# A change to a kernel

A Trainium2 kernel in raw Bass. Each change is traced through the code before it is run; then its result is given, and at the end why.

## The inputs

From the reference program:

~~~python
D_MODEL = 2048
BATCH = 1
SEQ = 256
DEPTH = 1
HEAD_DIM = 64
NSA_WIDTH = D_MODEL // 2
NSA_HEADS = NSA_WIDTH // HEAD_DIM
NSA_KV_HEADS = NSA_HEADS // 4
NSA_KV_WIDTH = NSA_KV_HEADS * HEAD_DIM
CMP_BLOCK = 32
CMP_STRIDE = 16
CMP_HIDDEN = 4 * HEAD_DIM
SEL_BLOCK = 64
SEL_TOPK = 16
WINDOW = 512
Q_BLOCK = 128
SEL_FORCE = 1.0e4
MLSTM_WIDTH = D_MODEL // 4
MLSTM_HEADS = 4
MLSTM_HEAD_DIM = MLSTM_WIDTH // MLSTM_HEADS
MLSTM_CHUNK = 64
MLSTM_CONV = 4
CONV_CHANNELS = D_MODEL // 4
CONV_WIDTH = 31
MIX_WIDTH = NSA_WIDTH + MLSTM_WIDTH + CONV_CHANNELS
IN_SPLITS = (NSA_WIDTH, NSA_KV_WIDTH, NSA_KV_WIDTH, NSA_KV_WIDTH, NSA_KV_WIDTH, NSA_KV_WIDTH, NSA_KV_WIDTH, 3 * NSA_HEADS, MLSTM_WIDTH, MLSTM_WIDTH, MLSTM_WIDTH, MLSTM_WIDTH, MLSTM_HEADS, MLSTM_HEADS, 2 * CONV_CHANNELS)
IN_WIDTH = sum(IN_SPLITS)
N_GROUPS = 4
EXPERTS_PER_GROUP = 8
N_EXPERTS = N_GROUPS * EXPERTS_PER_GROUP
EXPERT_HIDDEN = D_MODEL // 4
TOP_K_INNER = 2
MOE_BLOCK = 128
NORM_EPS = 1e-6
~~~

The reference program's inputs, by name, type and shape:

~~~text
x: float32 [1, 256, 2048]
attn_norm_g: float32 [1, 2048]
w_in: float32 [1, 2048, 5688]
cmp_pos_k: float32 [1, 32, 64]
cmp_w1_k: float32 [1, 2048, 256]
cmp_w2_k: float32 [1, 256, 64]
cmp_pos_v: float32 [1, 32, 64]
cmp_w1_v: float32 [1, 2048, 256]
cmp_w2_v: float32 [1, 256, 64]
nsa_out_g: float32 [1, 1024]
mlstm_conv_w: float32 [1, 4, 1024]
mlstm_conv_b: float32 [1, 1024]
mlstm_i_bias: float32 [1, 4]
mlstm_f_bias: float32 [1, 4]
mlstm_out_g: float32 [1, 512]
conv_w: float32 [1, 31, 512]
conv_b: float32 [1, 512]
conv_ln_g: float32 [1, 512]
conv_ln_b: float32 [1, 512]
w_out: float32 [1, 2048, 2048]
ffn_norm_g: float32 [1, 2048]
router_w_group: float32 [1, 2048, 4]
router_b_group: float32 [1, 4]
router_w_expert: float32 [1, 2048, 32]
router_b_expert: float32 [1, 4, 8]
expert_w_gate: float32 [1, 32, 2048, 512]
expert_w_up: float32 [1, 32, 2048, 512]
expert_w_down: float32 [1, 32, 512, 2048]
final_norm_g: float32 [2048]
~~~

## The kernel

This version passes the check below. Parts that the changes do not touch are left out, as marked.

~~~python
from contextlib import ExitStack
import concourse.bass as bass
import numpy as np
from concourse import mybir
F32 = mybir.dt.float32
I32 = mybir.dt.int32
ALU = mybir.AluOpType
ACT = mybir.ActivationFunctionType
AX = mybir.AxisListType.X
P = 128
T = 256
TT = T // P
# ... lines 13 to 22 left out
E, EG, EI = 32, 4, 8
SLOTS = 64
RING = 6
CHUNKS = 6
BLOCKS = 9
# ... lines 28 to 32 left out
NV = len(STEP)
# ... lines 34 to 169 left out
def build(nc, x, attn_norm_g, w_in, cmp_pos_k, cmp_w1_k, cmp_w2_k, cmp_pos_v, cmp_w1_v, cmp_w2_v, nsa_out_g,
# ... lines 171 to 173 left out
    with ExitStack() as ctx:
        def sb(name, shape, dt=F32, stack=ctx):
            return stack.enter_context(nc.sbuf_tensor(name, shape, dt))
        def sem(name):
            return ctx.enter_context(nc.semaphore(name))
        PS = ctx.enter_context(nc.psum_tensor("PS", [P, 8, 512], F32))
# ... lines 180 to 183 left out
        ones = sb("ones", [P, P])
        upto = sb("upto", [P, P])
        before = sb("before", [P, P])
        small_c = sb("small_c", [P, 8])
        EPS_C, LN_EPS_C, ONE_C, ZERO_C = (small_c[:, i:i + 1] for i in range(4))
# ... lines 189 to 191 left out
        row_id = sb("row_id", [E, 1])
# ... lines 193 to 250 left out
        sg = sb("sg", [P, 4, SLOTS])
# ... lines 252 to 258 left out
        rank_p = sb("rank_p", [P, TT, NV])
        wgt_p = sb("wgt_p", [P, TT, NV])
        rw_t = sb("rw_t", [E, 2 * TT, P])
        perm = sb("perm", [E, NV])
        sort_k = sb("sort_k", [E, 3, NV])
        order_i = sb("order_i", [1, NV], I32)
# ... lines 265 to 269 left out
        ovt = sb("ovt", [E, 7])
        own = sb("own", [E, 3, BLOCKS])
        blk_f = sb("blk_f", [P, 3 * BLOCKS])
        blk_i = sb("blk_i", [1, 3 * BLOCKS + 1], I32)
# ... lines 274 to 282 left out
        lg_t = sg[:, :, :].rearrange("p a b -> p (a b)")
# ... lines 284 to 349 left out
        pv_done = sem("pv_done")
        o_saved = sem("o_saved")
        den_ready = sem("den_ready")
        cmp_shifted = sem("cmp_shifted")
        cmp_exp = sem("cmp_exp")
        x_again = sem("x_again")
        mo_gated = sem("mo_gated")
        osq_ready = sem("osq_ready")
        oms_done = sem("oms_done")
        oroot = sem("oroot")
        attn_out = sem("attn_out")
        out_done = sem("out_done")
        prod_done = sem("prod_done")
        part_added = sem("part_added")
        mix_summed = sem("mix_summed")
        w_summed = sem("w_summed")
        out_added = sem("out_added")
        ffn_ssq = sem("ffn_ssq")
        ffn_root = sem("ffn_root")
        xn_ready = sem("xn_ready")
        xn_turned = sem("xn_turned")
        xnT_ready = sem("xnT_ready")
        logits_done = sem("logits_done")
        logits_turned = sem("logits_turned")
        logits_saved = sem("logits_saved")
        fold_ready = sem("fold_ready")
        route_max = sem("route_max")
        route_exp = sem("route_exp")
        picks_ready = sem("picks_ready")
        counted = sem("counted")
        ranks_done = sem("ranks_done")
        blocks_step = sem("blocks_step")
        blocks_pe = sem("blocks_pe")
        blocks_ready = sem("blocks_ready")
        roww_ready = sem("roww_ready")
        ffn_summed = sem("ffn_summed")
        slots_ready = sem("slots_ready")
        wgt_ready = sem("wgt_ready")
        sort_turned = sem("sort_turned")
# ... lines 389 to 394 stand in the diff
        g_saved = sem("g_saved")
        w_used = [sem(f"w_used{c}") for c in range(CHUNKS)]
        h_saved = sem("h_saved")
        h_turned_e = sem("h_turned_e")
        silu_done = sem("silu_done")
        hid_ready = sem("hid_ready")
        y_saved_a = sem("y_saved_a")
        y_saved_d = sem("y_saved_d")
        sw_filled = sem("sw_filled")
        sw_saved = sem("sw_saved")
        sc_filled = sem("sc_filled")
        sc_added = sem("sc_added")
        ov_loaded = [sem(f"ov_loaded{c}") for c in range(CHUNKS)]
        ov_step = sem("ov_step")
        ov_sel = sem("ov_sel")
        ov_pe = sem("ov_pe")
        ov_act = sem("ov_act")
        ov_dve = sem("ov_dve")
        ov_end = sem("ov_end")
        ov_left = sem("ov_left")
        fin_ssq = sem("fin_ssq")
        fin_sum = sem("fin_sum")
        fin_rstd = sem("fin_rstd")
        fin_root = sem("fin_root")
        fin_ready = sem("fin_ready")
        fin_scaled = sem("fin_scaled")
        last_loaded = sem("last_loaded")
        last_filled = sem("last_filled")
        last_gained = sem("last_gained")
        stored = sem("stored")
        block = ctx.enter_context(nc.Block())
        w_in_v = w_in[0].rearrange("(k p) n -> p k n", p=P)
        w1_v = {"w1k": cmp_w1_k[0].rearrange("(k p) n -> p k n", p=P),
                "w1v": cmp_w1_v[0].rearrange("(k p) n -> p k n", p=P)}
        wo_heads = w_out[0, 0:1024, :].rearrange("(p g i d) n -> p g d i n", p=2, g=2, i=HPG)
        wo_rest = w_out[0, 1024:2048, :].rearrange("(k p) n -> p k n", p=P)
        ring_flat = ring[:, :, :, :].rearrange("p s k n -> p s (k n)")
        gate_v = expert_w_gate[0].rearrange("e (c p j) n -> e c p (j n)", c=2, j=8)
        up_v = expert_w_up[0].rearrange("e (c p j) n -> e c p (j n)", c=2, j=8)
# ... lines 434 to 458 left out
        for first, _ in OUT_SLOTS:
            slot_total[first] += 16 * OUT_DMAS
            out_at.append(slot_total[first])
        @block.sync
        def _(sp):
# ... lines 464 to 547 left out
            sp.wait_ge(order_ready, 1)
            def overflow():
                sp.wait_ge(blocks_ready, 3)
                wanted = sp.value_load(blk_i[0:1, 3 * BLOCKS:3 * BLOCKS + 1], min_val=0, max_val=BLOCKS)
                with sp.If(wanted > 0):
                    with sp.Fori(0, BLOCKS) as b:
# ... lines 554 to 565 left out
            for n in range(STATIC, E):
                if n == E - 1:
                    overflow()
                e = sp.value_load(order_i[0:1, n:n + 1], min_val=0, max_val=E - 1)
# ... lines 570 to 582 left out
        def _(pool):
            done = [0]
            def step(ins):
                done[0] += 1
                ins.then_inc(const_step, 1)
                pool.wait_ge(const_step, done[0])
# ... lines 589 to 593 left out
            step(pool.memset(ones[:, :], 1.0))
# ... lines 595 to 599 left out
            step(pool.memset(before[:, :], 1.0))
            triangle(before[:, :], -1, 0.0, 1, -1)
# ... lines 602 to 620 left out
            step(pool.iota(row_id[:, :], [[0, 1]], base=0, channel_multiplier=1,
# ... lines 622 to 662 left out
        def _(pe):
            def keep_warm(bank, times, n=14):
                for _ in range(times):
                    pe.matmul(PS[:, bank, 0:n * (EG + E)], ones[:, :],
                              roww[:, 0:n, :].rearrange("p k n -> p (k n)"), start=True, stop=True)
# ... lines 668 to 688 left out
            pe.matmul(PS[:, 0, :], ones[:, :], x1[:, 1, 0:512], start=True, stop=True)
            for k in range(DK):
# ... lines 691 to 695 left out
                if k == 4:
                    pe.wait_ge(rstd_step, 2)
                    pe.wait_ge(hT_even, 2)
                    pe.matmul(PS[:, 4, 0:T], ones[:, :], diag[:, 0, 0:T], start=True, stop=True)\
# ... lines 700 to 715 left out
            def forget_sum():
# ... lines 717 to 719 left out
                pe.matmul(PS[:, 4, 4:8], ones[:, :], ml[:, 3, 0, :], start=True, stop=False)
# ... lines 721 to 734 left out
            def spread_gates():
                pe.wait_ge(diag_ready, 1)
                for t, b in ((0, 4), (1, 7)):
                    mm = pe.matmul(PS[:, b, :], ones[:, :], diag[:, t, :], start=True, stop=True)
# ... lines 739 to 907 left out
            def out_part(v, features, first, last):
# ... lines 909 to 911 left out
                for k in features:
                    if k in (0, 4):
                        pe.wait_ge(attn_out, HPG * (STEPS.index((k // 4, t)) + 1))
                    mm = pe.matmul(PS[:, v, :], mix[:, k, t * P:(t + 1) * P], ring[:, a:b + 1:b - a, k, :],
                                   start=(first and k == features[0]), stop=(last and k == features[-1]))
# ... lines 917 to 992 left out
                    turn_chunk(0)
                if m == 3:
                    route_chunk(1)
                    turn_chunk(2)
                product(m, "t2")
                product(m, "t3")
                if m > 1:
                    route_chunk({2: 0, 3: 2}[m])
                product(m, "s4", range(0, 6))
                if m == 3:
                    turn_chunk(3, (1,))
                product(m, "s4", range(6, 8))
            pe.wait_ge(part_added, 9)
            keep_warm(4, 1, 8)
            turn_chunk(3, (0,))
            keep_warm(4, 1)
            route_chunk(3)
            pe.wait_ge(fold_ready, 1)
            pe.wait_ge(logits_saved, 2)
            for t in range(TT):
                mm = pe.matmul(PS[:, 5, 64 * t:64 * t + EG + E], lg_t[0:64 + EG + E, t * P:(t + 1) * P],
                               fold[0:64 + EG + E, :], start=True, stop=True)
            mm.then_inc(logits_done, 1)
            keep_warm(4, 5)
            pe.wait_ge(picks_ready, 1)
            A = ro[:, 0, :, :]
            pe.matmul(PS[:, 5, 0:E], before[:, :], A[:, 0, :], start=True, stop=True)
            pe.matmul(PS[:, 5, 64:64 + E], ones[:, :], A[:, 0, :], start=True, stop=False)
            pe.matmul(PS[:, 5, 64:64 + E], before[:, :], A[:, 1, :], start=False, stop=True).then_inc(ranks_done, 1)
            for t in range(TT):
                pe.matmul(PS[0:E, 4, 0:1], A[:, t, :], ones[:, 0:1], start=(t == 0), stop=(t == TT - 1))
            for t in range(TT):
                mm = pe.matmul(PS[0:E, 4, 64:64 + E], ones[:, 0:E], A[:, t, :], start=(t == 0), stop=(t == TT - 1))
            mm.then_inc(counted, 1)
            def sort_turn():
                pe.wait_ge(wgt_ready, 1)
                for j, table in enumerate((rank, wgt)):
                    for t in range(TT):
                        mm = pe.transpose(PS[0:E, 5, (2 * j + t) * P:(2 * j + t + 1) * P], table[:, t, :], ident[:, :])
                mm.then_inc(sort_turned, 1)
# ... lines 1033 to 1048 stand in the diff
                if f >= 2:
                    pe.wait_ge(g_saved, n - 1)
                for k in (2 * f, 2 * f + 1):
                    for t in range(TT):
                        mm = pe.matmul(PS[:, 6 + f % 2, (k % 2) * P:(k % 2) * P + rows_of_group(q)], xn[:, t, k, :],
                                       sel[:, t, 0:rows_of_group(q)], start=(t == 0), stop=(t == TT - 1))
                mm.then_inc(g_filled, 1)
            def gate_up(c, part=0, column=0, width=SLOTS, slots=None, bank=0):
                gate_slot, up_slot = (CHUNK_SLOT[c // 2 * 2], CHUNK_SLOT[c // 2 * 2 + 1]) if slots is None else slots
                for j in range(4):
                    x_ = XG[:, part, 4 * c + j, column:column + width]
                    gate = pe.matmul(PS[0:width, bank, :], x_, weight_rows(gate_slot, 4 * (c % 2) + j),
                                     start=(c == 0 and j == 0), stop=(c == 3 and j == 3))
                    up = pe.matmul(PS[64:64 + width, bank, :], x_, weight_rows(up_slot, 4 * (c % 2) + j),
                                   start=(c == 0 and j == 0), stop=(c == 3 and j == 3))
                return gate, up
            def gate_up_small(c, part, column, slots):
                last = []
                for pair in (0, 2):
                    for u in range(2):
                        for j in (pair, pair + 1):
                            r = 64 * u + 32 * (j % 2)
                            mm = pe.matmul(PS[r:r + 32, 0, :], XG[:, part, 4 * c + j, column:column + 32],
                                           weight_rows(slots[u], 4 * (c % 2) + j),
                                           start=(c == 0 and pair == 0), stop=(c == 3 and pair == 2))
                        last.append(mm)
                return last[2:4]
            def hidden_turn(width=SLOTS):
                for k in range(4):
                    h = Hs[:, 256 * (k // 2) + k % 2:256 * (k // 2 + 1):2]
                    if width == 32:
                        mm = pe.matmul(PS[:, 1, k * P:k * P + 64], h, fold4[:, :], start=True, stop=True)
                        continue
                    mm = pe.transpose(PS[:, 1, k * P:(k + 1) * P], h, ident[:, :])
                return mm
            def down(c, width=SLOTS, slot=None):
                slot = CHUNK_SLOT[c] if slot is None else slot
                w = whole(slot).rearrange("p (j n) -> p j n", j=2)
                for j in range(2):
                    k = 2 * (c - 4) + j
# ... lines 1089 to 1250 left out
            def gather_room(q):
                pe.wait_ge(sel_ready, TT * (q + 1))
                pe.wait_ge(sw_saved, q)
                if added_by(added_at(FIRST[q]), 1):
                    pe.wait_ge(sc_added, added_by(added_at(FIRST[q]), 1))
            def gather_all(q):
                gather_room(q)
                for f in range(8):
                    gather(q, f)
            def first_gate_ups(q):
                if q:
                    if FIRST[q] == TWIN:
                        wide = max(s for s in range(TWIN) if WIDTH_AT[s] == SLOTS)
                        pe.wait_ge(y_saved_a, wide + 1)
                        pe.wait_ge(y_saved_d, wide + 1)
                        pe.wait_ge(g_saved, 8 * q + 8)
                        turn_weights(TWIN)
                        twin_gates()
                        gather_room(q + 1)
                        gather(q + 1, 0)
                        gather(q + 1, 1)
                        return
                    left = list(range(4 if q == 1 else 2, 8)) if GATHER_LATE[q - 1] else []
                    if q > 1 and left:
                        gather_room(q)
                    for c in range(4):
                        while left and left[0] < 2 * c + 3:
                            gather(q, left.pop(0))
                        pe.wait_ge(g_saved, 8 * q + 2 * c + 2)
                        if c == 0 and FIRST[q] == TWIN + 1:
                            pe.wait_ge(y_saved_a, TWIN + 1)
                        gate_ups(FIRST[q], c)
                    return
                keep_warm(7, 1, 8)
                pe.wait_ge(sel_ready, TT)
                pe.wait_ge(xn_ready, 4 * TT)
                for f in range(4):
                    gather(0, f)
                for c in range(4):
                    pe.wait_ge(g_saved, 2 * c + 2)
# ... lines 1291 to 1304 stand in the diff
                else:
                    for c in range(4):
                        gate_ups(s, c)
            def next_gather(s):
                q, i = STEP[s]
                if s in (AHEAD, AHEAD + 1):
                    pe.wait_ge(sel_ready, TT * (q + 2))
                    pe.wait_ge(sw_saved, q + 1)
                    pe.wait_ge(sc_added, added_by(added_at(s + 1), 1))
                    for f in range(4 * (s - AHEAD), 4 * (s - AHEAD) + 4):
                        gather(q + 1, f)
                    return
                if i == len(QUADS[q]) - 1 and q + 1 < len(QUADS) and not GATHER_LATE[q]:
                    gather_all(q + 1)
            def overflow():
                wanted = pe.value_load(blk_i[0:1, 3 * BLOCKS:3 * BLOCKS + 1], min_val=0, max_val=BLOCKS)
                with pe.If(wanted > 0):
                    with pe.Fori(0, BLOCKS) as b:
                        with pe.If(wanted > b):
                            pe.wait_ge(ov_sel, b + 1)
                            pe.wait_ge(sc_added, EARLY)
                            pe.wait_ge(sw_saved, len(QUADS) + 1)
                            pe.wait_ge(y_saved_a, NV - 1)
                            pe.wait_ge(y_saved_d, NV - 1)
                            for f in range(8):
                                if f >= 2:
                                    pe.wait_ge(ov_act, b * OV_ACT + (f - 1))
                                for k in (2 * f, 2 * f + 1):
                                    for t in range(TT):
                                        mm = pe.matmul(PS[:, 6 + f % 2, (k % 2) * 256:(k % 2) * 256 + SLOTS],
                                                       xn[:, t, k, :], sel[:, t, 0:SLOTS],
                                                       start=(t == 0), stop=(t == TT - 1))
                                mm.then_inc(ov_pe, 1)
                            for t in range(TT):
                                if t == 0:
                                    pe.wait_ge(ov_act, b * OV_ACT + 7)
                                mm = pe.transpose(PS[:, 6, t * P:(t + 1) * P], selw[:, t, 0:P], ident[:, :])
                            mm.then_inc(ov_pe, 1)
                            pe.wait_ge(ov_act, b * OV_ACT + 8)
                            for c in range(4):
                                pe.wait_ge(ov_loaded[c], b * CHUNK_INC + CHUNK_INC)
                            for c in range(4):
                                _, up = gate_up(c)
                            up.then_inc(ov_pe, 1)
                            pe.wait_ge(ov_act, b * OV_ACT + 10)
                            hidden_turn().then_inc(ov_pe, 1)
                            pe.wait_ge(ov_dve, b * OV_DVE + 1)
                            for c in range(4, 6):
                                pe.wait_ge(ov_loaded[c], b * CHUNK_INC + CHUNK_INC)
                                mm = down(c)
                            mm.then_inc(ov_pe, 1)
                            keep_warm(0, 2)
                            pe.wait_ge(ov_act, b * OV_ACT + 13)
                            for i in range(4):
                                t, cols = i // 2, i % 2
                                if i >= 2:
                                    pe.wait_ge(ov_dve, b * OV_DVE + i)
                                for c in range(2):
                                    mm = pe.matmul(PS[:, OV_BANK[i] + c, :], SW[0:SLOTS, OV_BUF, t * P:(t + 1) * P],
                                                   Y2[0:SLOTS, OV_BUF, (2 * cols + c) * 512:(2 * cols + c + 1) * 512],
                                                   start=True, stop=True)
                                mm.then_inc(ov_pe, 1)
                            pe.wait_ge(ov_end, b + 1)
                            pe.sem_inc(ov_left, 1)
                        with pe.Else():
                            keep_warm(3, 1)
                            pe.sem_inc(ov_pe, OV_PE)
            for s in range(NV):
                if s == STATIC:
                    pe.wait_ge(blocks_ready, 3)
                if s == NV - 1:
                    last_expert(s)
# ... lines 1377 to 1383 stand in the diff
                    turn_weights(s)
                    keep_warm(3, 1)
                    downs(s)
                    continue
                if s == FIRST[1] - 1:
                    gather_room(1)
                    gather(1, 0)
                    gather(1, 1)
                    turned_hidden(s)
                    gather(1, 2)
                    gather(1, 3)
                    downs(s)
                    continue
                turned_hidden(s)
                next_gather(s)
                downs(s)
                if STEP[s][1] == 0 and s != TWIN:
                    turn_weights(s)
                if s == NV - 2:
                    turn_last_weights()
        @block.scalar
        def _(act):
            def load_rows(dst, src, done=par_loaded):
                act.dma_start(dst, src).then_inc(done, 16)
            def at(name, n):
                return prow[PAR[name]:PAR[name] + n, :]
            with nc.allow_non_contiguous_dma(reason="a norm's weights, one column per feature block"):
                load_rows(attn_gc[:, :], attn_norm_g[0].rearrange("(k p) -> p k", p=P), gain_first)
            act_n = [0]
            def step(ins):
                act_n[0] += 1
                ins.then_inc(act_step, 1)
                act.wait_ge(act_step, act_n[0])
            act.wait_ge(consts_ready, 1)
            step(act.activation(st[:, 2:3], EPS_C, ACT.Sqrt, bias=ZERO_C))
            for t in range(TT):
                act.wait_ge(x_loaded[t], 16)
                step(act.activation(hn[:, t, :], x1[:, t, :], ACT.Square, bias=ZERO_C, accum_out=st[:, t:t + 1]))
            act.activation(st[:, 2:4], st[:, 0:2], ACT.Sqrt, bias=EPS_C, scale=1.0 / D).then_inc(rstd_step, 1)
            act.wait_ge(gain_first, 16)
            for k in range(DK):
                if k // 2 % 2:
                    act.wait_ge(h_turned, k // 2 + 1)
                    ins = act.activation(hT[:, k, :], PS[:, 2 + (k // 2) % 6, (k % 2) * T:(k % 2 + 1) * T], ACT.Copy,
                                         scale=attn_gc[:, k:k + 1])
# ... lines 1429 to 1459 left out
            def conv_silu():
                act.wait_ge(mconv_step, 8 * ML_TAPS)
                act.activation(mqk, mqk, ACT.Silu, bias=ZERO_C).then_inc(mconv_out, 1)
            @piece
            def forget_logs():
                act.wait_ge(forget_step, 1)
                act.activation(ml[:, 1, :, :], ml[:, 0, :, :], ACT.Exp, bias=ZERO_C).then_inc(forget_step, 1)
                act.wait_ge(forget_step, 2)
                act.activation(ml[:, 2, :, :], ml[:, 1, :, :], ACT.Ln, bias=ONE_C).then_inc(forget_step, 1)
            @piece
            def ln_std():
                act.wait_ge(ln_step, 3)
                act.activation(pT[:, 0, 0:T], PS[:, 6, 0:T], ACT.Sqrt, bias=LN_EPS_C).then_inc(ln_step, 1)
            @piece
            def conv_result():
                act.wait_ge(ln_step, 5)
                for c in range(CT):
                    act.activation(cacc[:, c, :], cacc[:, c, :], ACT.Silu, bias=par[:, PAR["ln_b"] + c:PAR["ln_b"] + c + 1],
                                   scale=par[:, PAR["ln_g"] + c:PAR["ln_g"] + c + 1]).then_inc(conv_out, 1)
            @piece
            def decays():
                act.wait_ge(gm_ready, 1)
                for h in range(ML_H):
                    act.activation(gmb[:, h, 0, :], gmb[:, h, 0, :], ACT.Exp, bias=ml[:, 7, 0, h:h + 1])\
                        .then_inc(decay_ready, 1)
                    act.activation(gmb[:, h, 1:3, :], gmb[:, h, 1:3, :], ACT.Exp, bias=ml[:, 7, 1, h:h + 1])\
                        .then_inc(decay_ready, 1)
                act.activation(ml[:, 8, :, :], ml[:, 9, :, :], ACT.Exp, bias=ZERO_C).then_inc(decay_ready, 1)
# ... lines 1488 to 1495 left out
            def mlstm_root():
                act.wait_ge(hm_sq, 1)
                act.activation(ml[:, 11, :, :], ml[:, 10, :, :], ACT.Sqrt, bias=EPS_C, scale=1.0 / ML_D)\
# ... lines 1499 to 1517 left out
            def save_unit(u):
# ... lines 1519 to 1527 left out
                elif part == "small":
                    b = b[:, 0:SMALL]
                    step(act.activation(gates[:, i, 0:48], b[:, 0:48], ACT.Sigmoid, bias=ZERO_C))
# ... lines 1531 to 1545 left out
                else:
                    step(act.activation(hid[0:60, 0:256], b[0:60], ACT.Silu, bias=ZERO_C[0:60]))
                    dst, b, f = hid[64:124, 0:256], b[64:124], ACT.Silu
                if f == ACT.Copy:
                    return act.activation(dst, b, f, scale=scale)
                return act.activation(dst, b, f, bias=ZERO_C[0:b.shape[0]] if part != "w1v" else small_c[64:124, 3:4])
# ... lines 1552 to 1564 left out
            def exponents(s, saves):
                p, t = STEPS[s]
                u, w = s % 2, P * (t + 1)
                for i in range(HPG):
                    act.wait_ge(max_ready, HPG * s + i + 1)
                    for g in range(2):
                        for br in range(2):
                            x_ = sc[u][:, g, i, br, 0:w]
                            e = act.activation(x_, x_, ACT.Exp, bias=rs[:, u, 0, g, i, 1 + br:2 + br],
# ... lines 1574 to 1578 left out
                act.activation(sc_c[:, u, :, :, :], sc_c[:, u, :, :, :], ACT.Exp, bias=ZERO_C).then_inc(cmp_exp, 1)
# ... lines 1580 to 1601 left out
            def head_root(s):
                act.wait_ge(oms_done, s + 1)
                act.activation(PS[:, 6 + s % 2, :], PS[:, 6 + s % 2, :], ACT.Sqrt, bias=EPS_C).then_inc(oroot, 1)
# ... lines 1605 to 1616 left out
            act.activation(mo[:, :, :], mo[:, :, :], ACT.Sigmoid, bias=ZERO_C).then_inc(mo_gated, 1)
# ... lines 1618 to 1630 left out
            for v in range(4 * TT):
# ... lines 1632 to 1640 left out
                act.activation(Hs[:, :], x1[:, t, m * 512:(m + 1) * 512], ACT.Square,
                               bias=ZERO_C, accum_out=ssq[:, t, m:m + 1]).then_inc(ffn_ssq, 1)
            act.wait_ge(ffn_summed, 1)
            act.activation(st[:, 8:10], st[:, 6:8], ACT.Sqrt, bias=EPS_C, scale=1.0 / D).then_inc(ffn_root, 1)
# ... lines 1645 to 1650 left out
            act.activation(rt[:, 10, :], rt[:, 9, :], ACT.Exp, bias=ZERO_C).then_inc(route_exp, 1)
            act.activation(ro[:, 7, :, 0:EG], ro[:, 6, :, 0:EG], ACT.Exp, bias=ZERO_C).then_inc(route_exp, 1)
# ... lines 1653 to 1669 left out
            def twin_gated():
                act.wait_ge(w_used[2], TWIN + 1)
                act.activation(Hs[:, :], PS[:, 0, :], ACT.Silu, bias=ZERO_C).then_inc(silu_done, 1)
            def gated(s):
# ... lines 1674 to 1676 left out
                act.activation(sg[:, :, 0:WIDTH_AT[s]], HT[:, :, 0:WIDTH_AT[s]], ACT.Silu, bias=ZERO_C)\
# ... lines 1678 to 1693 left out
                    mm.then_inc(y_saved_a, 1)
                    return
                act.activation(Y2[r:r + WIDTH_AT[s], buf, 0:1024],
                               PS[0:WIDTH_AT[s], 2:4, :].rearrange("p a b -> p (a b)"), ACT.Copy).then_inc(y_saved_a, 1)
            def weights(q):
                act.wait_ge(sw_filled, q + 1)
                rows = rows_of_group(q)
                act.activation(SW[0:rows, q % 2, :], PS[0:rows, 6, 0:T], ACT.Copy).then_inc(sw_saved, 1)
            def gathered(q, steps=range(8)):
                for f in steps:
                    act.wait_ge(g_filled, 8 * q + f + 1)
                    save_gather(q, f)
            def overflow():
                act.wait_ge(blocks_ready, 3)
                wanted = act.value_load(blk_i[0:1, 3 * BLOCKS:3 * BLOCKS + 1], min_val=0, max_val=BLOCKS)
                with act.If(wanted > 0):
                    with act.Fori(0, BLOCKS) as b:
                        with act.If(wanted > b):
                            for f in range(8):
                                act.wait_ge(ov_pe, b * OV_PE + (f + 1))
                                save_overflow(f)
                            act.wait_ge(ov_pe, b * OV_PE + 9)
                            act.activation(SW[0:64, OV_BUF, :], PS[0:64, 6, 0:T], ACT.Copy).then_inc(ov_act, 1)
                            act.wait_ge(ov_pe, b * OV_PE + 10)
                            act.activation(Hs[:, :], PS[:, 0, :], ACT.Copy).then_inc(ov_act, 1)
                            act.wait_ge(ov_pe, b * OV_PE + 11)
                            act.activation(sg[:, :, :], HT[:, :, 0:SLOTS], ACT.Silu, bias=ZERO_C).then_inc(ov_act, 1)
                            act.wait_ge(ov_pe, b * OV_PE + 12)
                            for half in range(2):
                                act.activation(Y2[0:64, OV_BUF, 1024 * half:1024 * (half + 1)],
                                               PS[64 * half:64 * half + 64, 2:4, :].rearrange("p a b -> p (a b)"),
                                               ACT.Copy).then_inc(ov_act, 1)
                            act.wait_ge(ov_end, b + 1)
                            act.sem_inc(ov_left, 1)
                        with act.Else():
                            act.sem_inc(ov_act, OV_ACT)
            for s in range(NV):
                q, i = STEP[s]
                if s == NV - 1:
# ... lines 1733 to 1738 stand in the diff
                    gathered(q + 1, range(2))
                    result(s)
                    gathered(q + 1, range(2, 8))
                    continue
                hidden(s)
                if s == FIRST[1] - 1:
                    gathered(1, range(2))
                    gated(s)
                    gathered(1, range(2, 4))
                    result(s)
                    gathered(1, range(4, 8))
                    continue
                gated(s)
                if s == 0:
                    weights(0)
                last = i == len(QUADS[q]) - 1 and q + 1 < len(QUADS)
                if s in (AHEAD, AHEAD + 1):
                    gathered(q + 1, range(4 * (s - AHEAD), 4 * (s - AHEAD) + 4))
                elif last and not GATHER_LATE[q]:
                    gathered(q + 1)
                if s == NV - 1:
                    last_result(0)
                    continue
                result(s)
                if i == 0 and q:
                    weights(q)
                if s == NV - 2:
                    act.wait_ge(sw_filled, len(QUADS) + 1)
                    act.activation(last_sw, PS[:, 6, 0:T], ACT.Copy).then_inc(sw_saved, 1)
                if last and GATHER_LATE[q]:
                    gathered(q + 1)
            step(act.activation(st[:, 12:13], EPS_C, ACT.Sqrt, bias=ZERO_C))
            square = XG[:, :, :, :].rearrange("p a k n -> p (a k n)")
            def last_square(n, src, total):
                act.activation(square[:, 1024 * n:1024 * (n + 1)], src, ACT.Square, bias=ZERO_C, accum_out=total)\
                    .then_inc(fin_ssq, 1)
            def last_root(t):
                act.wait_ge(fin_ssq, 3 + t)
                act.wait_ge(fin_sum, 1)
                act.activation(st[:, 12 + t:13 + t], ssq[:, t, 1:2], ACT.Sqrt, bias=st[:, 10 + t:11 + t], scale=1.0 / D)\
# ... lines 1779 to 1794 left out
        def _(dve):
            dve_n = [0]
            def step(ins):
                dve_n[0] += 1
                ins.then_inc(dve_step, 1)
                dve.wait_ge(dve_step, dve_n[0])
# ... lines 1801 to 1837 left out
            for j in range(TAPS):
                for c in range(CT):
# ... lines 1840 to 1842 left out
                    else:
                        dve.wait_ge(conv_step, CT * (j - 1) + c + 1)
                        ins = dve.scalar_tensor_tensor(out=cacc[:, c, :], in0=src, scalar=w, in1=cacc[:, c, :],
                                                       op0=ALU.mult, op1=ALU.add)
                    ins.then_inc(conv_step, 1)
            def key_taps(first, last):
                for j in range(first, last):
                    for c in range(8):
# ... lines 1851 to 1854 left out
                        else:
                            dve.wait_ge(mconv_step, 8 * (j - 1) + c + 1)
                            ins = dve.scalar_tensor_tensor(out=mqk[:, c, :], in0=src, scalar=w, in1=mqk[:, c, :],
# ... lines 1858 to 1883 left out
            for t in range(TT):
                ins = dve.tensor_tensor(diag[:, t, :].rearrange("p (h s) -> p h s", h=ML_H),
# ... lines 1886 to 1900 left out
            for b, name in enumerate(("pos_k", "pos_v")):
                pos = par[:, PAR[name]:PAR[name] + CMP_J].unsqueeze(2).broadcast_to([P, CMP_J, 60])
                ins = dve.tensor_tensor(blk[:, b, :, :], blk[:, b, :, :], pos, ALU.add)
# ... lines 1904 to 2075 left out
            for m in (1, 2, 3):
# ... lines 2077 to 2085 left out
                for t in range(TT):
                    ins = dve.tensor_tensor(quarters[:, t, :, :], of[1].unsqueeze(1).broadcast_to([P, 2, 256]),
# ... lines 2088 to 2152 left out
            def add_scattered(n):
# ... lines 2154 to 2157 left out
                first = not added_by_part(n, t, cols)
                if first:
# ... lines 2160 to 2165 left out
                if first:
# ... lines 2167 to 2176 left out
            def select(q):
                table = rank_p if q else rank
                for t in range(TT):
                    for v, col, n, w in runs(q):
                        ins = dve.tensor_tensor(
# ... lines 2182 to 2188 left out
            def weigh(q):
                table = wgt_p if q else wgt
                dve.wait_ge(sel_ready, TT * (q + 1))
                for t in range(TT):
                    for v, col, n, w in runs(q):
                        ins = dve.tensor_tensor(
                            selw[:, t, col:col + n * w].rearrange("p (a b) -> p a b", a=n),
                            selw[:, t, col:col + n * w].rearrange("p (a b) -> p a b", a=n),
                            table[:, t, v:v + n].unsqueeze(2).broadcast_to([P, n, w]), ALU.mult)
                ins.then_inc(selw_ready, 1)
            dve.wait_ge(slots_ready, 1)
            select(0)
            made = [0]
            def listed(ins):
                made[0] += 1
                ins.then_inc(blocks_step, 1)
                dve.wait_ge(blocks_step, made[0])
            n_tok, more, first, end, key, place, cap = (ovt[:, i:i + 1] for i in range(7))
            dve.wait_ge(counted, 1)
            dve.wait_ge(slots_ready, 2)
            count_c, count_r = PS[0:E, 4, 0:1], PS[0:E, 4, 64:64 + E]
            dyn = E - STATIC
            step(dve.scalar_tensor_tensor(out=key, in0=count_c, scalar=SORT_MUL, in1=SORT_TIE, op0=ALU.mult, op1=ALU.add))
            step(dve.scalar_tensor_tensor(out=sort_k[:, 0, 0:E], in0=count_r, scalar=32.0, in1=countdown[0:E, :],
                                          op0=ALU.mult, op1=ALU.add))
            step(dve.tensor_scalar(sort_k[:, 1, 0:dyn], sort_k[:, 0, 0:dyn], key, None, ALU.is_gt))
            step(dve.tensor_reduce(place, sort_k[:, 1, 0:dyn], AX, ALU.add))
            step(dve.tensor_tensor(place, place, SORT_ADD, ALU.add))
            step(dve.tensor_scalar(perm[:, :], rank_at[:, :], place, None, ALU.is_equal))
            step(dve.tensor_tensor(sort_k[:, 2, :], perm[:, :], width_at[:, :], ALU.mult))
            step(dve.tensor_reduce(cap, sort_k[:, 2, :], AX, ALU.add))
            listed(dve.tensor_tensor(n_tok, count_c, cap, ALU.subtract))
            listed(dve.tensor_scalar(more, n_tok, 0.0, None, ALU.is_gt))
            for r in (1, 2):
                listed(dve.scalar_tensor_tensor(out=more, in0=n_tok, scalar=float(r * SLOTS), in1=more,
                                                op0=ALU.is_gt, op1=ALU.add))
            dve.wait_ge(route_exp, 2)
            step(dve.tensor_reduce(rt[:, 3, :], ro[:, 7, :, 0:EG], AX, ALU.add))
            step(dve.reciprocal(rt[:, 4, :], rt[:, 3, :]))
            step(dve.tensor_scalar(rt[:, 5, :], rt[:, 10, :], 1.0, None, ALU.add))
            step(dve.reciprocal(rt[:, 6, :], rt[:, 5, :]))
            step(dve.tensor_tensor(rt[:, 7, :], rt[:, 4, :], rt[:, 6, :], ALU.mult))
            step(dve.tensor_tensor(rt[:, 8, :], rt[:, 7, :], rt[:, 10, :], ALU.mult))
            step(dve.tensor_tensor(ro[:, 5, :, :], one1, wide(7, E), ALU.mult))
            step(dve.tensor_tensor(ro[:, 10, :, :], one2, wide(8, E), ALU.mult))
            dve.tensor_tensor(wgt[:, :, :], ro[:, 5, :, :], ro[:, 10, :, :], ALU.add).then_inc(wgt_ready, 1)
            dve.wait_ge(wgt_ready, 1)
# ... lines 2236 to 2249 stand in the diff
                                            op0=ALU.is_lt, op1=ALU.mult))
            listed(dve.tensor_scalar(own[:, 1, :], number, first, float(SLOTS), ALU.subtract, ALU.mult))
            listed(dve.tensor_scalar(own[:, 1, :], own[:, 1, :], cap, 1.0, ALU.add, ALU.add))
# ... lines 2253 to 2263 stand in the diff
                wanted = dve.value_load(blk_i[0:1, 3 * BLOCKS:3 * BLOCKS + 1], min_val=0, max_val=BLOCKS)
                with dve.If(wanted > 0):
                    with dve.Fori(0, BLOCKS) as b:
                        with dve.If(wanted > b):
                            e = dve.value_load(blk_i[0:1, bass.ds(b, 1)], min_val=0, max_val=E - 1)
                            for t in range(TT):
                                dve.scalar_tensor_tensor(out=sel[:, t, 0:SLOTS], in0=slot_id[:, :],
                                                         scalar=blk_f[:, bass.ds(b + BLOCKS, 1)],
                                                         in1=rank[:, t, bass.ds(e, 1)].broadcast_to([P, SLOTS]),
                                                         op0=ALU.add, op1=ALU.is_equal).then_inc(ov_step, 1)
                            dve.wait_ge(ov_step, b * (TT + 1) + TT)
                            for t in range(TT):
                                ins = dve.tensor_tensor(selw[:, t, 0:SLOTS], sel[:, t, 0:SLOTS],
                                                        wgt[:, t, bass.ds(e, 1)].broadcast_to([P, SLOTS]), ALU.mult)
                            ins.then_inc(ov_step, 1)
                            dve.wait_ge(ov_step, b * (TT + 1) + TT + 1)
                            dve.tensor_tensor(sel[:, :, 0:SLOTS], sel[:, :, 0:SLOTS],
                                              st[:, 8:10].unsqueeze(2).broadcast_to([P, TT, SLOTS]), ALU.mult)\
                                .then_inc(ov_sel, 1)
                            dve.wait_ge(ov_act, b * OV_ACT + 11)
                            dve.tensor_tensor(hTe[:, :, 0:SLOTS], HT[:, :, SLOTS:2 * SLOTS], sg[:, :, :], ALU.mult)\
                                .then_inc(ov_dve, 1)
                            for i in range(4):
                                dve.wait_ge(ov_pe, b * OV_PE + (13 + i))
                                y = x1[:, i // 2, (i % 2) * 1024:(i % 2 + 1) * 1024]
                                dve.tensor_tensor(y, PS[:, OV_BANK[i]:OV_BANK[i] + 2, :].rearrange("p a b -> p (a b)"), y,
                                                  ALU.add).then_inc(ov_dve, 1)
                            dve.wait_ge(ov_dve, b * OV_DVE + OV_DVE)
                            dve.sem_inc(ov_end, 1)
                        with dve.Else():
                            dve.sem_inc(ov_dve, OV_DVE)
                            dve.sem_inc(ov_sel, 1)
                            dve.sem_inc(ov_step, TT + 1)
                            dve.sem_inc(ov_end, 1)
            def last_result(half):
                dve.wait_ge(w_used[4 + half], NV)
                if half:
                    dve.wait_ge(sc_filled, NG - 1)
                dve.tensor_copy(last_y[64:128, :], PS[64:128, 2 + half, :]).then_inc(y_saved_d, 1)
            for s in range(NV):
# ... lines 2304 to 2320 left out
                else:
                    up = w if w == 32 else SLOTS
                    dve.tensor_tensor(hTe[:, :, 0:w], HT[:, :, up:up + w], sg[:, :, 0:w], ALU.mult).then_inc(hid_ready, 1)
# ... lines 2324 to 2395 left out
~~~

## The check

Each version is built for the chip and then run in the instruction-level simulator with its race detector on. The run must end, and the outputs must be finite and agree with the reference within bounds. A version can fail by a data race, a semaphore race, a deadlock, NaN or inf, wrong values, a read of memory that it has not written, or a refusal by the build. The simulator fills memory that was never written with NaN and refuses most reads of bytes that still belong to an earlier tile.

## Change 1, to the kernel above

~~~diff
--- before.py
+++ after.py
@@ -389,6 +389,7 @@
         sort_ready = sem("sort_ready")
         sort_spread = sem("sort_spread")
         order_ready = sem("order_ready")
+        order_turned = sem("order_turned")
         selw_ready = sem("selw_ready")
         sel_ready = sem("sel_ready")
         g_filled = sem("g_filled")
@@ -1033,16 +1034,18 @@
             def sort_spreads():
                 pe.wait_ge(sort_ready, 1)
                 for j in range(2 * TT):
-                    pe.matmul(PS[:, 4, 64 * j:64 * j + NV], rw_t[:, j, :], perm[:, :], start=True, stop=True)
+                    mm = pe.matmul(PS[:, 4, 64 * j:64 * j + NV], rw_t[:, j, :], perm[:, :], start=True, stop=True)
+                mm.then_inc(sort_spread, 1)
+            def order_row():
                 pe.matmul(PS[0:1, 4, 256:256 + NV], row_id[:, :], perm[:, :], start=True, stop=True)\
-                    .then_inc(sort_spread, 1)
+                    .then_inc(order_turned, 1)
             def block_starts():
                 pe.wait_ge(blocks_step, 4)
-                pe.matmul(PS[0:E, 5, 0:1], before[0:E, 0:E], ovt[:, 1:2], start=True, stop=True)\
+                pe.matmul(PS[0:E, 4, 300:301], before[0:E, 0:E], ovt[:, 1:2], start=True, stop=True)\
                     .then_inc(blocks_pe, 1)
             def block_lists():
                 pe.wait_ge(blocks_step, 12)
-                pe.matmul(PS[:, 5, 64:64 + 3 * BLOCKS], ones[0:E, :], own[:, :, :].rearrange("e a b -> e (a b)"),
+                pe.matmul(PS[:, 4, 320:320 + 3 * BLOCKS], ones[0:E, :], own[:, :, :].rearrange("e a b -> e (a b)"),
                           start=True, stop=True).then_inc(blocks_pe, 1)
             def gather(q, f):
                 n = 8 * q + f
@@ -1291,14 +1294,12 @@
                     gate_ups(0, c)
                     if c == 1:
                         sort_turn()
-                        gather(0, 4)
-                        gather(0, 5)
-                        sort_spreads()
-                        gather(0, 6)
+                        order_row()
                         block_starts()
-                        gather(0, 7)
-                    if c == 2:
+                        for f in range(4, 8):
+                            gather(0, f)
                         block_lists()
+                sort_spreads()
             def gates_of(s):
                 if STEP[s][1] == 0:
                     first_gate_ups(STEP[s][0])
@@ -1377,7 +1378,6 @@
                     continue
                 gates_of(s)
                 if s == 0:
-                    keep_warm(3, 1)
                     pe.wait_ge(h_saved, 1)
                     pe.wait_ge(slots_ready, 4)
                     hidden_turn(WIDTH_AT[s]).then_inc(h_turned_e, 1)
@@ -1733,6 +1733,7 @@
                     overflow()
                 if s == 0:
                     gathered(0)
+                    step(act.activation(sg[:, 0, 0:1], ZERO_C, ACT.Silu, bias=ZERO_C))
                 if s == TWIN:
                     weights(q)
                     twin_gated()
@@ -2236,14 +2237,11 @@
             weigh(0)
             dve.wait_ge(sort_turned, 1)
             dve.tensor_copy(rw_t[:, :, :].rearrange("e a b -> e (a b)"), PS[0:E, 5, :]).then_inc(sort_ready, 1)
-            dve.wait_ge(sort_spread, 1)
-            spread_t = PS[:, 4, 0:256].rearrange("p (a t n) -> p a t n", a=2, t=TT)
+            dve.wait_ge(order_turned, 1)
             dve.tensor_copy(order_i[:, :], PS[0:1, 4, 256:256 + NV]).then_inc(order_ready, 1)
-            step(dve.tensor_copy(rank_p[:, :, :], spread_t[:, 0, :, 0:NV]))
-            step(dve.tensor_copy(wgt_p[:, :, :], spread_t[:, 1, :, 0:NV]))
             dve.wait_ge(blocks_pe, 1)
             number = slot_id[0:E, 0:BLOCKS]
-            listed(dve.tensor_copy(first, PS[0:E, 5, 0:1]))
+            listed(dve.tensor_copy(first, PS[0:E, 4, 300:301]))
             listed(dve.tensor_tensor(end, first, more, ALU.add))
             listed(dve.tensor_scalar(own[:, 0, :], number, first, None, ALU.is_ge))
             listed(dve.scalar_tensor_tensor(out=own[:, 2, :], in0=number, scalar=end, in1=own[:, 0, :],
@@ -2253,11 +2251,15 @@
             listed(dve.tensor_tensor(own[:, 1, :], own[:, 1, :], own[:, 2, :], ALU.mult))
             listed(dve.tensor_scalar(own[:, 0, :], own[:, 2, :], row_id[:, :], None, ALU.mult))
             dve.wait_ge(blocks_pe, 2)
-            lists = PS[:, 5, 64:64 + 3 * BLOCKS]
+            lists = PS[:, 4, 320:320 + 3 * BLOCKS]
             dve.tensor_copy(blk_f[:, :], lists).then_inc(blocks_ready, 1)
             dve.tensor_copy(blk_i[:, 0:3 * BLOCKS], lists[0:1, :]).then_inc(blocks_ready, 1)
             step(dve.tensor_reduce(blk_n[:, :], lists[0:1, 2 * BLOCKS:3 * BLOCKS], AX, ALU.add))
             dve.tensor_copy(blk_i[:, 3 * BLOCKS:3 * BLOCKS + 1], blk_n[:, :]).then_inc(blocks_ready, 1)
+            dve.wait_ge(sort_spread, 1)
+            spread_t = PS[:, 4, 0:256].rearrange("p (a t n) -> p a t n", a=2, t=TT)
+            step(dve.tensor_copy(rank_p[:, :, :], spread_t[:, 0, :, 0:NV]))
+            step(dve.tensor_copy(wgt_p[:, :, :], spread_t[:, 1, :, 0:NV]))
             def overflow():
                 dve.wait_ge(blocks_ready, 3)
                 dve.wait_ge(sw_filled, len(QUADS) + 1)
~~~

### Trace

1. The diff in order.
 - New semaphore `order_turned`.
 - `sort_spreads` keeps four matmuls into bank 4 (columns `64*j` on) and increments `sort_spread`.
 - New `order_row` writes `PS[0:1, 4, 256:256+NV]` and increments `order_turned`.
 - `block_starts` moves from bank 5 column 0 to bank 4 column 300.
 - `block_lists` moves from bank 5 columns 64..90 to bank 4 columns 320..346.
 - PE order at c == 1 becomes `sort_turn`, `order_row`, `block_starts`, gathers 4..7, `block_lists`. `sort_spreads` runs after c == 3.
 - A `keep_warm(3, 1)` at s == 0 goes.
 - ACT gains a Silu into `sg[:, 0, 0:1]`.
 - DVE reads `order_i` after `order_turned`, reads `first` and `lists` from bank 4, and copies `rank_p` and `wgt_p` after the lists.

2. Operands of `order_row`. It reads `row_id` (written by `pool.iota` in the constants) and `perm`, and it has no wait of its own. Just before it, `sort_turn` executes `pe.wait_ge(wgt_ready, 1)`. On DVE, `step(dve.tensor_scalar(perm[:, :], ...))` waits for its own completion before the instruction that increments `wgt_ready`. `perm` is therefore complete. The operands are fp32 [32,1] and [32,NV], with output on one partition, which is legal.

3. Does `order_row` hit older reads of bank 4? `count_c` and `count_r` are read by `step` and `listed` instructions, and the last of them, `n_tok`, waits on `blocks_step` 1. All precede `wgt_ready`. Closed by that wait.

4. Column overlap in bank 4. The spread ends at 192+NV. `order_row` starts at 256, the starts use 300 and the lists use 320..346. The definition of `STEP` is left out; with NV equal to the 32 experts, `order_row` ends at 287 and the byte ranges are disjoint. All are under 512. Every matmul is a lone `start=True, stop=True` group, so cleared written-bits in the bank spoil no accumulation.

5. `block_starts` against `order_i`.
 - PE issues `order_row` with `.then_inc(order_turned, 1)`, then `pe.wait_ge(blocks_step, 4)`. The four increments are `n_tok`, `more`, and the two trips r = 1, 2. All come before `wgt_ready`, so this wait is already met when `sort_turn` starts.
 - PE therefore writes `PS[0:E, 4, 300:301]` directly after `order_row`.
 - DVE executes `dve.wait_ge(order_turned, 1)` and then `dve.tensor_copy(order_i[:, :], PS[0:1, 4, 256:256 + NV])`, reading bank 4, partition 0.
 - Both touch bank 4, quadrant 0. Is there a wait of DVE on `block_starts` before this copy? `dve.wait_ge(blocks_pe, 1)` stands after the copy. Is there a wait of PE on the copy? `order_ready` is not awaited on PE before `block_starts`. Neither direction is ordered.
 - The Trainium skill's PSUM page says that a TensorE write and a VectorE read of one bank and quadrant collide even at disjoint columns, with an error and wrong data, and that guarding is to be by bank.
 - Before the change, `block_starts` wrote bank 5 while `order_i` was read from bank 4. The bank 5 read into `rw_t` was ordered by `sort_ready`, awaited in `sort_spreads`.

6. Is the overlap likely in time? DVE first copies 512 columns into `rw_t`, so `block_starts` usually finishes earlier. That is timing only; no semaphore holds it.

7. `block_lists` against earlier DVE reads. It waits for `blocks_step` 12. Counting: 4 before, `first` 5, `end` 6, `own[0]` 7, `own[2]` 8, two `own[1]` 9 and 10, the product 11, `own[0]` with `row_id` 12. The read of `first` is waited for at 5, and `order_i` precedes it in DVE's FIFO. The bank 4 write here is ordered.

8. `sort_spreads` against the reads of `lists`. After `block_lists`, PE runs the gate and up products for c = 2 and 3, then `pe.wait_ge(sort_ready, 1)`, already met by the `rw_t` copy. It then writes bank 4 on all partitions. DVE reads `PS[:, 4, 320:347]` for `blk_f`, `blk_i` and the reduction after `blocks_pe` 2. Does PE wait for `blocks_ready`? Not here; the printed `pe.wait_ge(blocks_ready, 3)` comes at s == STATIC. The intervening waits visible are `g_saved`, which ACT serves. This is a second unordered pair in one bank, again on bytes that do not overlap. The intervening matmuls make a real overlap less likely but order nothing.

9. Deadlock. Gathers 4..7 wait on `g_saved` up to 6, served by ACT's `gathered(0)`. `block_lists` needs DVE, which needs `sort_turned`, `order_turned` and `blocks_pe` 1, all issued earlier on PE. DVE's later `sort_spread` wait needs only PE passing c = 3, whose weights do not depend on DVE's moved copies in the printed lines. No cycle appears. Each new wait has one producer, so no semaphore is ambiguous.

10. `rank_p` and `wgt_p` now come later, but both are still `step` copies ahead of the later `select` and `weigh` calls for q > 0, as far as the printed order shows. The values are the same.

11. The Silu on `sg[:, 0, 0:1]`. `sg` aliases `lg_t`, last read by the logits matmuls; `g_filled` 8 comes later on PE, and matmuls complete in order. `gated(0)` then overwrites `sg` on ACT after `step` has waited. Closed. Removing `keep_warm(3, 1)` takes no wait with it, and its output was not data.

12. Weighing. Bytes, counts and waits for progress hold. What stays open is bank 4: `block_starts` against `order_i` first, then `sort_spreads` against `lists`. Neither is ordered by any semaphore, and the rest of the printed code around these tables keeps such pairs in separate banks. The forecast is a PSUM bank conflict reported as a data race. The doubt is whether the detector judges by order within a bank or only by overlapping bytes or actual times.

Verdict before the run: it fails with a data race (chance of passing: 36 in 100).

### Result

The version failed with a data race.

~~~text
PsumBankConflict: PSUM bank conflict (core 0): DVE READ(PS) and the earlier PE WRITE(PS) both use PSUM bank 4, partitions 0-31, and nothing orders them: the earlier instruction is PE instruction #1514 and engine DVE is only synchronized with PE instructions through #1513.
Prior Instruction I-3138 :  PE Matmult wait:S[blocks_step]>=4 out=[dt.float32@PS_set+2348:[[4096, 32], [1, 1]]] in=[dt.float32@ovt_set+1:[[7, 32], [1, 1]], dt.float32@before_set:[[128, 32], [1, 32]]] start_tensor_calc=True stop_tensor_calc=True tile_size=(32, 32) tile_position=(0, 0)  update:S[blocks_pe]++1
Current Instruction I-8389 : DVE TensorCopy wait:S[order_turned]>=1 out=[dt.int32@order_i_set:[[32, 1], [1, 32]]] in=[dt.float32@PS_set+2304:[[4096, 1], [1, 32]]]  update:S[order_ready]++1
~~~

## Trying a fix

Step 5 found it: PE #1514, waiting only on `blocks_step`, writes at 2348 (bank 4, column 300), while DVE reads `order_i` from 2304 (column 256); both touch partitions 0-31. `block_starts` needs `order_ready`. Step 8's same slip needs `blocks_ready` 3 before `sort_spreads`.

~~~diff
--- before.py
+++ after.py
@@ -1033,4 +1033,5 @@
                 mm.then_inc(sort_turned, 1)
             def sort_spreads():
+                pe.wait_ge(blocks_ready, 3)
                 pe.wait_ge(sort_ready, 1)
                 for j in range(2 * TT):
@@ -1041,4 +1042,5 @@
                     .then_inc(order_turned, 1)
             def block_starts():
+                pe.wait_ge(order_ready, 1)
                 pe.wait_ge(blocks_step, 4)
                 pe.matmul(PS[0:E, 4, 300:301], before[0:E, 0:E], ovt[:, 1:2], start=True, stop=True)\
~~~

The first wait puts `block_starts` after the `order_i` copy; the second puts the spread after every read of `lists`, since the reduction is a `step` before increment 3. DVE reaches both increments using only `order_row`, `block_starts` and `block_lists`, all issued earlier on PE, so no cycle appears. The remaining risk is a later bank 4 or `sg` access in left-out lines, or a hidden conflict; a pass is likelier than not. Chance of passing: 82 in 100.

The patched version passed the check.

The run confirms that the two waits together pass the check; it was not made on a chip, and neither wait was tested alone. The patch cures the fault, giving up the overlap of `block_starts` with the `order_i` copy, and of the spread with the block lists' copies. "both touch partitions 0-31": the copy reads only partition 0 of that quadrant. "using only": `dve.wait_ge(sort_turned, 1)` stands first too.

## Why change 1 failed

The unit that needs an order is the PSUM bank and quadrant, not the bytes. Before the change `block_starts` wrote bank 5, whose `rw_t` read was ordered by `sort_ready`, awaited in `sort_spreads`.

A chip would be harmed too if the accesses overlap in time: the Trainium skill's PSUM page has a TensorE write and a VectorE read in one bank and quadrant raise `PSUM_COLLISION` and return wrong data.

The trace in hindsight. Step 5 decided it, with the exact pair of the message. One phrase there is loose: the wait is "already met when `sort_turn` starts". `sort_turn` itself begins with `pe.wait_ge(wgt_ready, 1)`, so it is sure to be met only once that wait returns; the finding stands. Recounts hold: `blocks_step` 4 and 12, `g_saved` 6, spread columns ending at 224.

Step 12's doubt is settled: disjoint bytes in one bank are reported. Step 6's "usually finishes earlier" is a guess about timing; the message does call the PE write the earlier one.

Step 8's second pair, `sort_spreads` against `lists`, is not named by the message, and no run had only the first pair mended. The patched version orders it by `blocks_ready` 3. Steps 10 and 11 lean on left-out lines.

To carry over. When a change packs another matmul result into a PSUM bank that VectorE or ScalarE reads or writes, check each pair of accesses by two engines to one bank and quadrant: waits, direct or through another engine, must put one access before the other. Disjoint columns order nothing.
